# A change to a kernel

A Trainium2 kernel in raw Bass. Each change is traced through the code before it is run; then its result is given, and at the end why.

## The inputs

From the reference program:

~~~python
D_MODEL = 2048
BATCH = 1
SEQ = 512
DEPTH = 2
CHUNK = 64
HEAD_DIM = 64
D_MIX = D_MODEL
A_HEADS = (D_MIX // 2) // HEAD_DIM
A_WIDTH = A_HEADS * HEAD_DIM
A_LEFT_CHUNKS = 8
A_BAND = (A_LEFT_CHUNKS + 1) * CHUNK
MAX_REL_DIST = 128
B_HEADS = (D_MIX - A_WIDTH) // HEAD_DIM
B_WIDTH = B_HEADS * HEAD_DIM
B_KV_HEADS = max(1, B_HEADS // 8)
B_KV_WIDTH = B_KV_HEADS * HEAD_DIM
B_WINDOW = 128
B_BAND_CHUNKS = max(1, B_WINDOW // CHUNK)
B_BAND = B_BAND_CHUNKS * CHUNK
ROPE_THETA = 10000.0
EPS = 1e-6
NEG = -1e30
COL_SIZES = [A_WIDTH, A_WIDTH, A_WIDTH, A_WIDTH, B_WIDTH, B_KV_WIDTH, B_KV_WIDTH, B_WIDTH]
D_IN = sum(COL_SIZES)
SPLITS = [int(v) for v in np.cumsum(COL_SIZES)[:-1]]
kernel_name = "hybrid_chunked_relbias_swa_sink_gated"
_drawn_inputs = setup_inputs
def setup_inputs(seed: int = 0) -> dict:
    key = jax.random.key(seed)
    ks = jax.random.split(key, 8)
    x = jax.random.normal(ks[0], (BATCH, SEQ, D_MODEL), jnp.float32)
    norm_g = 1.0 + 0.02 * jax.random.normal(ks[1], (DEPTH, D_MODEL), jnp.float32)
    w_in = jax.random.normal(ks[2], (DEPTH, D_MODEL, D_IN), jnp.float32) * (D_MODEL ** -0.5)
    a_rel_bias = 0.1 * jax.random.normal(ks[3], (DEPTH, A_HEADS, 2 * MAX_REL_DIST + 1), jnp.float32)
    b_sinks = 0.5 * jax.random.normal(ks[4], (DEPTH, B_HEADS), jnp.float32)
    w_out = jax.random.normal(ks[5], (DEPTH, D_MIX, D_MODEL), jnp.float32) * (D_MIX ** -0.5)
    final_norm_g = 1.0 + 0.02 * jax.random.normal(ks[6], (D_MODEL,), jnp.float32)
    return {"x": x, "norm_g": norm_g, "w_in": w_in, "a_rel_bias": a_rel_bias,
            "b_sinks": b_sinks, "w_out": w_out, "final_norm_g": final_norm_g}
def setup_inputs(seed=0):
    import zlib
    import numpy as np
    out = dict(_drawn_inputs(seed))
    spreads = {}
    factors = {'norm_g': 8.0, 'a_rel_bias': 8.0, 'b_sinks': 8.0, 'final_norm_g': 2.79}
    for name, (base, spread) in spreads.items():
        noise = np.random.default_rng([zlib.crc32(name.encode()), seed]).standard_normal(out[name].shape)
        drawn = base * np.exp(spread * noise) if base else spread * noise
        out[name] = __import__('jax').numpy.asarray(drawn.astype(out[name].dtype))
    for name, factor in factors.items():
        out[name] = (out[name] * factor).astype(out[name].dtype)
    return out
~~~

## The kernel

This version passes the check below. Parts that the changes do not touch are left out, as marked.

~~~python
from contextlib import ExitStack
import numpy as np
import concourse.bass as bass
from concourse import mybir
F32 = mybir.dt.float32
F32R = mybir.dt.float32r
ALU = mybir.AluOpType
ACT = mybir.ActivationFunctionType
P = 128
SEQ = 512
D_MODEL = 2048
DEPTH = 2
HEAD_DIM = 64
CHUNK = 64
# ... lines 15 to 20 left out
SCALE = HEAD_DIM ** -0.5
NEG = -1e30
LOWEST = 3.0e38
KT = D_MODEL // P
QT = SEQ // P
PAIRS = A_WIDTH // P
PTS = 4
KC = KT // PTS
A_SLOTS = 4 * PAIRS
# ... lines 30 to 36 stand in the diff
STEPS_B = UNITS_B * E_B
# ... lines 38 to 44 stand in the diff
TURN_AT = 3
VALUES_AT = 5
TILES_B = (("q", 2), ("q", 3), ("g", 0), ("q", 4), ("q", 5), ("g", 1), ("q", 6), ("q", 7),
# ... lines 48 to 59 left out
ARENA = SEQ * 2 + 2 * PT_A
N_CONST = 6
def trunk(nc, xT, w, rb, sinks, gains, cos, sin, eye, flip, ext, xs, out):
    with ExitStack() as ctx:
# ... lines 64 to 67 left out
        def sem(name):
            return ctx.enter_context(nc.semaphore(name))
        act_hi = sb("act_hi", [P, KT, SEQ], F32R)
        act_lo = sb("act_lo", [P, KT, SEQ], F32R)
        xy = sb("xy", [P, KT, SEQ])
        w_raw = sb("w_raw", [P, 2, KT * P])
        w_hi = sb("w_hi", [P, 2, KT * P], F32R)
        w_lo = sb("w_lo", [P, 2, KT * P], F32R)
        strips = sb("strips", [P, 2, SEQ])
        arena = sb("arena", [P, ARENA], F32R)
        k_st = sb("k_st", [P, 2, 2, SEQ], F32R)
        v_st = sb("v_st", [P, 2048], F32R)
        probs = sb("probs", [P, 2, SEQ])
# ... lines 81 to 100 left out
        t_q, t_k, t_sw, t_ot, t_gate, t_graw, t_cos = (temp[:, i, :] for i in range(7))
        t_v = t_q
        res = [t_q, t_k]
# ... lines 104 to 116 left out
        ps_proj = [bank("ps_proj0"), bank("ps_proj1")]
        ps_s2 = ctx.enter_context(nc.psum_tensor("ps_s", [P, 2, SEQ], F32))
        ps_s = [ps_s2[:, 0, :], ps_s2[:, 1, :]]
        ps_t = [bank("ps_t0"), bank("ps_t1")]
        ps_o = [bank("ps_o0"), bank("ps_o1")]
# ... lines 122 to 128 left out
        w_in = [sem("w_in0"), sem("w_in1")]
# ... lines 130 to 133 left out
        first_done = sem("first_done")
        x_ready = sem("x_ready")
        x_stored = sem("x_stored")
        h_hi_done = sem("h_hi_done")
        h_lo_done = sem("h_lo_done")
        w_hi_done = sem("w_hi_done")
        w_lo_done = sem("w_lo_done")
        proj_done = sem("proj_done")
        rows_done = sem("rows_done")
        part_done = sem("part_done")
        proj_free = sem("proj_free")
# ... lines 145 to 179 left out
        y_lo_done = sem("y_lo_done")
        res_in = [sem("res_in0"), sem("res_in1")]
        s_low = sem("s_low")
# ... lines 183 to 188 stand in the diff
        carried = sem("carried")
        out_stored = sem("out_stored")
        rows_out = w_raw[:, :, :].rearrange("p b (k c) -> p (b k) c", c=SEQ // 2)
        w_v = w.rearrange("n p c -> (n p) c")
        block = ctx.enter_context(nc.Block())
        def tile0(L):
            return L * TILES
# ... lines 196 to 217 left out
        def chunk(c):
            return slice(c * KC * P, (c + 1) * KC * P)
# ... lines 220 to 225 left out
        def turned_views(pt, ps, e):
            i = e % QT
            first = pt[:, i * P:(i + 1) * P]
            dst = bass.AP(tensor=first.tensor, offset=first.offset,
                          ap=[list(first.ap[0]), [PT_STEP, i + 1], [1, P]])
            return dst, ps[:, 0:(i + 1) * P].rearrange("p (k c) -> p k c", c=P)
        def low_scores(n):
            out = []
            for j0, nj, keys in runs(n):
                src = ps_s2[:, j0:j0 + nj, :].rearrange("p j (r c) -> p j r c", r=2)[:, :, :, P:P + keys]
                dst = probs[:, n % 2, :].rearrange("p (j r c) -> p j r c", j=2, r=2)[:, j0:j0 + nj, :, 0:keys]
# ... lines 237 to 240 left out
        def out_cols(n, rows, h):
            cols = ps_o[n % 2][rows, :].rearrange("p (j r c) -> p r j c", j=2, r=2)
# ... lines 243 to 245 left out
        LAST = DEPTH - 1
        LAST_O = tile0(LAST) + IN_TILES
        LAST_PAIR = OUT_TILES - 2
        WIDE = ((0, 2), (2, 4), (6, 4), (10, 4))
        def tokens(h):
            return slice(h * SEQ // 2, (h + 1) * SEQ // 2)
        def half_bank(h, s):
# ... lines 253 to 258 stand in the diff
            return sq[0] if j % 4 == 2 else probs[:, 1, :]
        def sq_first_count(j):
            return j // 2 + 1 + (0 if j % 2 else KT // 2)
        def carry_wait(eng):
            eng.sem_inc(carried, 1)
        @block.sync
        def _(sp):
            def prefetch(T, s):
                sp.wait_ge(w_lo_done, T * PTS + (s + 1) * PTS)
                sp.dma_start(w_raw[:, s % 2, :], w_v[bass.ds(T * P + (s + 2) * P, P), :]).then_inc(w_in[s % 2], 16)
# ... lines 269 to 274 left out
            def swap(L, r, tile, src):
                sp.wait_ge(proj_free, tile + 1)
                carry_wait(sp)
                if r:
                    sp.wait_ge(rope_done, L * ROPES + r)
                    carry_wait(sp)
                for i in range(4):
                    sp.dma_start(t_sw[32 * i:32 * i + 32, :], src[32 * (i ^ 1):32 * (i ^ 1) + 32, :]).then_inc(swapped, 16)
            def load_residual(L, j, par):
                with sp.If(L < 1):
                    rows = xT[:, j, :] if isinstance(j, int) else xT[:, bass.ds(j, 1), :].rearrange("p o s -> p (o s)")
                    sp.dma_start(res[par], rows).then_inc(res_in[par], 16)
                with sp.If(L > 0):
                    sp.dma_start(res[par], xs[bass.ds(j * P, P), :]).then_inc(res_in[par], 16)
            def store_x(L, j):
# ... lines 290 to 295 stand in the diff
                k, n = X_FIRST[c], X_TILES[c]
                sp.dma_start(xy[:, k:k + n, :], xT[:, k:k + n, :]).then_inc(x_in[c], 16)
            for c in range(PTS):
# ... lines 299 to 318 left out
            with sp.Fori(0, DEPTH) as L:
# ... lines 320 to 340 left out
                sp.wait_ge(q_done, pair_b(L, PAIRS))
                carry_wait(sp)
                with sp.If(L > 0):
                    sp.wait_ge(x_stored, 16 * OUT_TILES)
                for s in range(2):
# ... lines 346 to 360 stand in the diff
                    sp.wait_ge(out_made, h * KT + k + n)
                    rows = rows_out[:, k:k + n, :] if h else xy[:, k:k + n, tokens(0)]
                    sp.dma_start(out[:, h, k:k + n, :], rows).then_inc(out_stored, 16)
            sp.wait_ge(out_stored, 16 * (len(stores[0]) + len(stores[1])))
            sp.wait_ge(x_stored, (DEPTH - 1) * 16 * OUT_TILES)
        @block.tensor
        def _(pe):
            def product(dst, n, k, start, stop):
                wh = w_hi[:, n % 2, k * P:(k + 1) * P]
# ... lines 370 to 373 left out
            def project(T, s, pt, ready=None, ps=None, count=None, split=None):
                ps = ps_proj[s % 2] if ps is None else ps
                for k in range(pt * KC, (pt + 1) * KC):
                    if k % KC == 0:
                        if split is None:
                            pe.wait_ge(w_lo_done, T * PTS + (s * PTS + k // KC + 1))
                        else:
                            pe.wait_ge(w_lo_second, split)
                    if ready is not None:
                        ready(k)
                    last = k == KT - 1
                    mm = product(ps[:, :], s, k, k == 0, last)
                    if last:
                        mm.then_inc(proj_done, 1)
                if count is not None:
                    mm.then_inc(count, 1)
# ... lines 390 to 497 left out
            def mean_square(L):
                pe.wait_ge(presum, L * 2 + 2)
                for t in range(QT):
                    mm = pe.matmul(ps_s[0][:, t:t + 1], acc[1][:, t * P:(t + 1) * P], ones_sb[:, 0:1],
                                   start=t == 0, stop=t == QT - 1, skip_group_check=True)
                mm.then_inc(ms_done, 1)
            def mean_square_half(h):
                sources = ((acc[1], presum, LAST * 2 + 3), (sq[0], half_sq, h * 2 + 1), (sq[1], half_sq, h * 2 + 2))
                for n, (src, ready, count) in enumerate(sources):
                    pe.wait_ge(ready, count)
                    for t in (2 * h, 2 * h + 1):
                        mm = pe.matmul(ps_s[0][:, t:t + 1], src[:, t * P:(t + 1) * P], ones_sb[:, 0:1],
                                       start=n == 0 and t == 2 * h, stop=n == 2 and t == 2 * h + 1, skip_group_check=True)
                mm.then_inc(ms_done, 1)
            def spread_half(h):
                pe.wait_ge(root_done, DEPTH + h + 1)
                for t in (2 * h, 2 * h + 1):
                    mm = pe.matmul(spread_bank(h)[:, t * P:(t + 1) * P], r_cols[:, t:t + 1].to_broadcast([P, P]),
                                   eye_sb[:, :], start=True, stop=True)
                mm.then_inc(spread_done, 1)
# ... lines 518 to 524 stand in the diff
                    wh = w_hi[:, s, k * P:(k + 1) * P]
                    pe.matmul(dst, wh, act_hi[:, k, tokens(h)], start=k == 0, stop=False)
                    pe.matmul(dst, wh, act_lo[:, k, tokens(h)], start=False, stop=False)
# ... lines 528 to 533 stand in the diff
                    mm = pe.matmul(ps_s[1][:, t * P:(t + 1) * P], r_cols[:, t:t + 1].to_broadcast([P, P]), eye_sb[:, :],
                                   start=True, stop=True)
                mm.then_inc(spread_done, 1)
            pe.sem_inc(proj_done, 1)
            pe.sem_inc(rows_done, PTS - 1)
            pe.wait_ge(const_set, N_SET)
            for _ in range(WARM):
                pe.matmul(ps_t[0][:, 0:P], rstd[:, 0:P], rstd[:, 0:P], start=True, stop=True)
            for L in range(DEPTH):
                T = tile0(L)
                for pt in range(PTS):
                    project(T, 0, pt, ready=lambda k: pe.wait_ge(h_lo_done, L * KT + (k + 1)),
                            count=first_done if pt < PTS - 1 else None)
                    project(T, 1, pt, ps=ps_o[1], split=L * PTS + (pt + 1))
                for s in (2, 3):
                    for pt in range(PTS):
                        project(T, s, pt, ps=ps_o[0] if s == 2 else None)
                        if s == 2 and pt == PTS - 2:
# ... lines 552 to 559 left out
                O = T + IN_TILES
                def y_ready(k):
                    pe.wait_ge(y_lo_done, L * KT + (k + 1))
                for pt in range(PTS):
                    for s in range(2):
                        attend_b(L, POINTS_B + pt * 2 + s)
                        if pt == 0:
# ... lines 567 to 577 stand in the diff
                        project_half(h, s, c)
                        if h == 1 and s == 0 and c == 0:
                            mean_square_half(0)
# ... lines 581 to 585 left out
        def _(act):
            def copy(dst, src, scale=1.0):
                return nc.scalar.activation(dst, src, ACT.Copy, scale=scale)
            def split_w(T, s, c, freed=None):
                if c == 0:
                    act.wait_ge(w_in[s % 2], T * 8 + ((s - s % 2) * 8 + 16))
                if freed is not None and c < PTS - 1:
                    act.wait_ge(freed[0], freed[1] + (c + 1))
                elif c == 0 or freed is not None:
                    act.wait_ge(proj_done, T + s)
                copy(w_hi[:, s % 2, chunk(c)], w_raw[:, s % 2, chunk(c)]).then_inc(w_hi_done, 1)
# ... lines 597 to 666 left out
            def half_out_b(L, n):
                act.wait_ge(o_done, out_b(L, n) + 1)
                for h in range(2):
                    last = copy(t_halves(n, slice(64 * h, 64 * h + 64)), out_cols(n, slice(64 - 64 * h, P - 64 * h), h))
# ... lines 671 to 692 left out
                if not scores:
                    other()
            def square(L, j, half, par):
# ... lines 696 to 701 stand in the diff
                        p = s * PTS + pt
                        attend(att, p, lambda: split_w(T, s + 1, pt))
                        if p == 1:
# ... lines 705 to 707 left out
            def duties(T, L, p, nxt):
                kind, g = nxt
                if kind in ("a", "a_first"):
                    if p == (8 if kind == "a" else 12):
                        hi_q(lambda: act.wait_ge(proj_free, T + 2), g)
# ... lines 713 to 751 left out
            with act.Fori(0, DEPTH) as L:
                T = tile0(L)
                load_table(1)
                for c in range(PTS):
# ... lines 756 to 762 left out
                    for k in range(c * KC, (c + 1) * KC):
# ... lines 764 to 767 left out
                        act.wait_ge(x_ready, L * KT + (k + 1))
# ... lines 769 to 772 left out
                    if c == 0:
                        with act.If(L > 0):
                            act.wait_ge(w_in[1], 8 * TILES + 16)
                    copy(w_hi[:, 1, chunk(c)], w_raw[:, 1, chunk(c)]).then_inc(w_hi_second, 1)
                    with act.If(L < 1):
                        squares_first((c * KC + 1, c * KC + 3))
# ... lines 779 to 784 stand in the diff
                with act.If(L < 1):
                    for c in range(PTS - 1):
                        act.wait_ge(first_done, c + 1)
                        split_first(2, c, 32)
                    squares_first((0, 2))
                    act.wait_ge(proj_done, 2)
# ... lines 791 to 802 left out
                O = T + IN_TILES
                rows = (rows_done, L * ROWS_LAYER + (PTS - 1))
# ... lines 805 to 825 left out
                def last_weights(point):
                    if point == 56:
                        hi_ys(4, 8)
                    if 57 <= point < 60:
                        split_w(O, 1, point - 56, rows)
                        hi_ys(8 + (point - 57) * 2, 10 + (point - 57) * 2)
                    if point == 60:
                        hi_ys(14, 16)
                    if 60 <= point < 63:
                        split_w(O, 2, point - 60, parts)
# ... lines 836 to 856 stand in the diff
                for s in range(2):
                    if h == 0:
                        act.wait_ge(acc_done[s], DEPTH * (KT // 2 - s) + KT // 2 - 1)
                    act.wait_ge(half_ready, h * 2 + s + 1)
                    nc.scalar.activation(sq[s][:, tokens(h)], xy[:, LAST_PAIR + s, tokens(h)], ACT.Square).then_inc(half_sq, 1)
                if h == 0:
                    act.wait_ge(sq_done, DEPTH * KT + LAST_PAIR)
                act.wait_ge(ms_done, DEPTH + h + 1)
# ... lines 865 to 871 left out
        def _(dve):
            def low(dst, src, hi, scale=None):
                if scale is None:
                    return nc.vector.tensor_tensor(dst, src, hi, ALU.subtract)
                return nc.vector.scalar_tensor_tensor(out=dst, in0=src, scalar=scale, in1=hi, op0=ALU.mult,
                                                      op1=ALU.subtract)
            def split_w(T, s, c):
                dve.wait_ge(w_hi_done, T * PTS + (s * PTS + c + 1))
                low(w_lo[:, s % 2, chunk(c)], w_raw[:, s % 2, chunk(c)],
                    w_hi[:, s % 2, chunk(c)].bitcast(F32)).then_inc(w_lo_done, 1)
            def take(T, s, dst, scale=1.0, ps=None):
                dve.wait_ge(proj_done, T + (s + 2))
                nc.vector.scalar_tensor_tensor(out=dst, in0=(ps or ps_proj[s % 2])[:, :], scalar=scale, in1=rstd[:, :],
                                               op0=ALU.mult, op1=ALU.mult).then_inc(proj_free, 1)
# ... lines 886 to 1032 left out
            def duties(T, L, p, nxt):
                kind, g, v = nxt
                if p == PTS and kind == "a":
                    take(T, 0, t_graw, 0.5)
                if kind == "a_first":
                    if p == 12:
                        dve.wait_ge(ext_out, 16)
                        take(T, 0, t_graw, 0.5)
                        take(T, 1, t_q, ps=ps_o[1])
                        take(T, 2, t_k, ps=ps_o[0])
                    if p == 13:
                        lo_q(g)
                    if p == 14:
                        lo_k(v)
                if kind == "a":
                    if p == 8:
                        take(T, 1, t_q)
# ... lines 1050 to 1077 left out
            def phase_b(L, T, points, split):
                B = T + (A_SLOTS + 4)
                for point in points:
# ... lines 1081 to 1084 left out
                    elif point % PTS == 0 and point <= POINTS_B:
                        s = point // PTS - 1
                        kind, b = TILES_B[s]
# ... lines 1088 to 1098 left out
                    if point % PTS == 1 and 1 < point <= POINTS_B + 1:
                        kind, b = TILES_B[point // PTS - 1]
# ... lines 1101 to 1104 left out
            def residual(L, j, half, par, n):
                dve.wait_ge(proj_done, n + 2)
                dve.wait_ge(res_in[par], (L * (OUT_TILES // 2) + half) * 16 + 16)
                nc.vector.tensor_tensor(xy_tile(j), ps_proj[par][:, :], res[par], ALU.add
# ... lines 1109 to 1120 stand in the diff
                nc.vector.tensor_tensor(acc[1], acc[1], acc[0], ALU.add).then_inc(presum, 1)
                dve.wait_ge(sq_done, L * KT + KT)
                dve.wait_ge(presum, L * 2 + 1)
                nc.vector.tensor_tensor(acc[1], acc[1], sq[1], ALU.add).then_inc(presum, 1)
            def sums_first(js):
                for j in js:
                    sum_odd(0, j, j // 2, sq_first(j), sq_first_count(j))
# ... lines 1128 to 1135 left out
            def sum_odd(L, j, half, src=sq[1], count=None):
                dve.wait_ge(sq_done, L * KT + (j + 1) if count is None else count)
                if isinstance(half, int) and half == 0:
                    nc.vector.tensor_copy(acc[1], src).then_inc(acc_done[1], 1)
                else:
                    dve.wait_ge(acc_done[1], L * (KT // 2 - 1) + half)
                    nc.vector.tensor_tensor(acc[1], acc[1], src, ALU.add).then_inc(acc_done[1], 1)
# ... lines 1143 to 1152 left out
            nc.vector.memset(strips[64:P, :, SEQ - CHUNK:SEQ], NEG).then_inc(const_set, 1)
            with dve.Fori(0, DEPTH) as L:
                T = tile0(L)
                for c in range(PTS):
                    with dve.If(L < 1):
                        split_w(0, 0, c)
# ... lines 1159 to 1165 stand in the diff
                    dve.wait_ge(w_hi_second, L * PTS + (c + 1))
                    low(w_lo[:, 1, chunk(c)], w_raw[:, 1, chunk(c)],
                        w_hi[:, 1, chunk(c)].bitcast(F32)).then_inc(w_lo_second, 1)
                    with dve.If(L < 1):
                        sums_first(j for j in (c * KC + 1, c * KC + 3) if j < KT - 1)
                dve.wait_ge(w_lo_second, L * PTS + PTS)
                dve.sem_inc(w_lo_done, PTS)
# ... lines 1173 to 1207 left out
                O = T + IN_TILES
# ... lines 1209 to 1220 left out
                def last_weights(point):
                    if point == 56:
                        lo_ys(4, 8)
                    if 57 <= point < 60:
                        split_w(O, 1, point - 56)
                        lo_ys(8 + (point - 57) * 2, 10 + (point - 57) * 2)
                    if point == 60:
                        lo_ys(14, 16)
                    if 60 <= point < 63:
# ... lines 1230 to 1250 stand in the diff
                nc.vector.tensor_tensor(xy[:, LAST_PAIR + s, tokens(h)], half_bank(h, s)[:, tokens(h)], res[s][:, tokens(h)],
                                        ALU.add).then_inc(half_ready, 1)
            def root_half(h):
                dve.wait_ge(sqrt_done, DEPTH + h + 1)
                nc.vector.reciprocal(r_cols[:, 2 * h:2 * h + 2], r_cols[:, 2 * h:2 * h + 2]).then_inc(root_done, 1)
                dve.wait_ge(spread_done, DEPTH + h + 1)
            def finish_scaled(k, n):
                dve.wait_ge(scaled, k + n)
                rows = xy[:, k:k + n, tokens(1)]
                spread = spread_bank(1)[:, tokens(1)]
                spread = bass.AP(tensor=spread.tensor, offset=spread.offset, ap=[list(spread.ap[0]), [0, n], [1, SEQ // 2]])
                nc.vector.tensor_tensor(rows_out[:, k:k + n, :], rows, spread, ALU.mult).then_inc(out_made, n)
            def finish(h, ks):
                for k in ks:
                    if k >= LAST_PAIR:
                        dve.wait_ge(half_ready, h * 2 + k - LAST_PAIR + 1)
                    row = xy[:, k, tokens(h)]
# ... lines 1268 to 1274 stand in the diff
                    sum_odd(DEPTH, LAST_PAIR - 1, OUT_TILES // 2 - 2)
            dve.wait_ge(acc_done[0], DEPTH * (KT // 2) + KT // 2 - 1)
            dve.wait_ge(acc_done[1], DEPTH * (KT // 2 - 1) + KT // 2 - 1)
            nc.vector.tensor_tensor(acc[1], acc[1], acc[0], ALU.add).then_inc(presum, 1)
            residual_half(0, 0)
            residual_half(0, 1)
            root_half(0)
            finish(0, range(0, 6))
            residual_half(1, 0)
# ... lines 1284 to 1292 stand in the diff
        @block.gpsimd
        def _(pool):
            def sum_even(L, j, half, src=sq[0], count=None):
                pool.wait_ge(sq_done, L * KT + (j + 1) if count is None else count)
                if isinstance(half, int) and half == 0:
                    carry_wait(pool)
                    nc.gpsimd.tensor_copy(acc[0], src).then_inc(acc_done[0], 1)
                else:
                    pool.wait_ge(acc_done[0], L * (KT // 2) + half)
                    nc.gpsimd.tensor_tensor(acc[0], acc[0], src, ALU.add).then_inc(acc_done[0], 1)
# ... lines 1303 to 1333 left out
def tile_columns():
# ... lines 1335 to 1339 left out
    cols = []
    for u in range(PAIRS):
        cols += [base + u * P for base in (ag, aq, ak, av)]
    cols += [bk, bq, bq + P, bv]
    cols += [(bq if kind == "q" else bg) + b * P for kind, b in TILES_B]
    return cols
def kernel(**inputs):
# ... lines 1347 to 1358 stand in the diff
        "xT": np.ascontiguousarray(np.asarray(x)[0].T.reshape(KT, P, SEQ).transpose(1, 0, 2)),
        "w": w,
        "rb": np.ascontiguousarray(np.asarray(inputs["a_rel_bias"]).reshape(-1, REL)[:, ::-1]),
        "sinks": np.ascontiguousarray(np.asarray(inputs["b_sinks"]).reshape(-1, 2).T),
        "gains": np.ascontiguousarray(gains.reshape((DEPTH + 1) * KT, P).T),
# ... lines 1364 to 1372 left out
    xs = nc.dram_tensor("xs", (D_MODEL, SEQ), F32, kind="Internal").ap()
# ... lines 1374 to 1377 left out
~~~

## The check

Each version is built for the chip and then run in the instruction-level simulator with its race detector on. The run must end, and the outputs must be finite and agree with the reference within bounds. A version can fail by a data race, a semaphore race, a deadlock, NaN or inf, wrong values, a read of memory that it has not written, or a refusal by the build. The simulator fills memory that was never written with NaN and refuses most reads of bytes that still belong to an earlier tile. The race detector takes semaphore waits and drains, with what follows from them, as order. Queue order serves between TensorE's matmuls and transposes, except in the row-tile case below; on another engine it does not order a compute instruction's write after an earlier compute instruction's read, whatever the distance. It also counts as data races, when nothing orders them, two engines on one PSUM bank and 32-partition quadrant, reads included; two matmuls from different row tiles of one tiling mode into one bank and quadrant; and two Pool instructions in which different Q7 cores both read or both write the same 16 partitions, the cores being counted from each operand's start partition. A wait on an engine's compute instruction covers its earlier compute instructions. Most reads of SBUF or PSUM bytes last written under another tensor's name are refused, padding included.

## Change 1, to the kernel above

~~~diff
--- before.py
+++ after.py
@@ -30,7 +30,6 @@
 IN_TILES = (4 * A_WIDTH + 2 * B_WIDTH + 2 * KV_WIDTH) // P
 OUT_TILES = D_MODEL // P
 TILES = IN_TILES + OUT_TILES
-W_PAD = 2
 E_A = 8
 UNITS_B = PAIRS // 2
 E_B = 4
@@ -38,7 +37,14 @@
 E_LAYER = PAIRS * E_A + STEPS_B
 V_LAYER = PAIRS + 1
 ROPES = PAIRS + 1
-ROWS_LAYER = OUT_TILES // 2 * (PTS - 1)
+ROWS_LAYER = 2 * (PTS - 1)
+SUM_FIRST = 2
+SUM_END = (OUT_TILES // 2, OUT_TILES // 2 - 1)
+SUM_K = 4
+CHUNKS = (("s", 0), ("s", 1), ("p", 0), ("s", 2), ("p", 1), ("s", 3), ("p", 2), ("p", 3))
+BLOCKS = 7 * P
+PLAIN = 4 * P
+W11, W12, S3, W22, S1, S2, S4 = range(7)
 PV_A = (6, 11)
 TURN_A = tuple(range(2, 2 + E_A))
 SCORES_B = (2, 5, 8, 11, 15, 18, 21, 24, 28, 31, 34, 37, 41, 44, 47, 50)
@@ -183,6 +189,15 @@
         sink_copied = sem("sink_copied")
         out_made = sem("out_made")
         half_done = sem("half_done")
+        sum_in = [sem(f"sum_in{i}") for i in range(2)]
+        plain_in = [sem(f"plain_in{i}") for i in range(4)]
+        w_summed = sem("w_summed")
+        multiplied = sem("multiplied")
+        y_summed = sem("y_summed")
+        y_sum_hi = sem("y_sum_hi")
+        y_sum_lo = sem("y_sum_lo")
+        p1_copied = sem("p1_copied")
+        p_summed = sem("p_summed")
         half_ready = sem("half_ready")
         half_sq = sem("half_sq")
         scaled = sem("scaled")
@@ -253,6 +268,28 @@
             return (ps_t if h else ps_proj)[s]
         def spread_bank(h):
             return ps_o[0] if h else ps_s[1]
+        raw_f, hi_f, lo_f = (t[:, :, :].rearrange("p b c -> p (b c)") for t in (w_raw, w_hi, w_lo))
+        k_f = k_st[:, :, :, :].rearrange("p a h c -> p (a h c)")
+        def nth(L, o):
+            return sum(SUM_END[l] - SUM_FIRST for l in range(L)) + o - SUM_FIRST
+        def place(i):
+            kind, n = CHUNKS[i]
+            if kind == "s":
+                return slice(n % 2 * BLOCKS, (n % 2 + 1) * BLOCKS)
+            return slice(2 * BLOCKS + n * PLAIN, 2 * BLOCKS + (n + 1) * PLAIN)
+        def block_of(buf, n, b):
+            first = n % 2 * BLOCKS + b * P
+            return buf[:, first:first + P]
+        def y_sum(part, j):
+            i, r = divmod(j, 2)
+            buf = (k_f, v_st, arena, arena)[i]
+            first = (2048 if i == 3 else 0) + (part * 2 + r) * SEQ
+            return buf[:, first:first + SEQ]
+        def sum_banks(o):
+            return (ps_proj, ps_t) if o % 2 else (ps_o, ps_s)
+        def left_right(b):
+            return b[:, 0:SEQ // 2], b[:, SEQ // 2:SEQ]
+        w1, w2, u_sum = probs[:, 0, :], probs[:, 1, :], t_cos[:, 0:SEQ // 2]
         def sq_first(j):
             if j % 2:
                 return sq[1] if j % 4 == 3 else probs[:, 0, :]
@@ -290,6 +327,44 @@
                 with sp.If(L < DEPTH - 1):
                     sp.wait_ge(x_ready, L * KT + (j + (KT + 1)))
                     sp.dma_start(xs[bass.ds(j * P, P), :], xy_tile(j)).then_inc(x_stored, 16)
+            def exchange(l, o):
+                for s in range(2):
+                    j = 2 * o + s
+                    sp.wait_ge(x_ready, (l + 1) * KT + j - 1)
+                    sp.dma_start(res[s], xs[j * P:(j + 1) * P, :] if l else xT[:, j, :]).then_inc(res_in[s], 16)
+                    if l < LAST:
+                        sp.dma_start(xs[(j - 2) * P:(j - 1) * P, :], xy[:, j - 2, :]).then_inc(x_stored, 16)
+            def load_place(l, o, i, lows):
+                n = tile0(l) + IN_TILES + 2 * o
+                sp.wait_ge(w_lo_done, (n - 2) * PTS + lows)
+                kind, c = CHUNKS[i]
+                first = place(i).start
+                sp.dma_start(raw_f[:, first:first + PLAIN], w[n + (kind == "p")][:, c * PLAIN:(c + 1) * PLAIN]
+                             ).then_inc((sum_in[c % 2] if kind == "s" else plain_in[c]), 16)
+            def load_out(l):
+                exchange(l, 1)
+                for o in range(SUM_FIRST, SUM_END[l]):
+                    if o > SUM_FIRST:
+                        exchange(l, o - 1)
+                    order = (((0, 4), (1, 4), (2, 8), (4, 8), (6, 8), (7, 8)) if o == SUM_FIRST else
+                             ((2, 3), (0, 4), (4, 5), (1, 6), (6, 7), (7, 8)))
+                    for i, lows in order:
+                        load_place(l, o, i, lows)
+                    for par in range(2):
+                        sp.sem_inc(w_in[par], 16)
+                    load_place(l, o, 3, 9)
+                    load_place(l, o, 5, 10)
+                exchange(l, SUM_END[l] - 1)
+                n = tile0(l) + IN_TILES + 2 * SUM_END[l]
+                for s, lows in ((0, 6), (1, 8)):
+                    sp.wait_ge(w_lo_done, (n - 2) * PTS + lows)
+                    sp.dma_start(w_raw[:, s, :], w[n + s]).then_inc(w_in[s], 16)
+                if l < LAST:
+                    for j in (OUT_TILES - 2, OUT_TILES - 1):
+                        sp.wait_ge(x_ready, (l + 1) * KT + j + 1)
+                        sp.dma_start(xs[j * P:(j + 1) * P, :], xy[:, j, :]).then_inc(x_stored, 16)
+                else:
+                    exchange(l, OUT_TILES // 2 - 1)
             def load_chunk(n, c):
                 sp.dma_start(w_raw[:, n % 2, chunk(c)], w[n][:, chunk(c)]).then_inc(w_first[n][c], 16)
             def load_x(c):
@@ -346,15 +421,11 @@
                     load_residual(L, s, s)
                 for s in range(2):
                     prefetch(T + IN_TILES, s)
-                with sp.Fori(1, OUT_TILES // 2) as o:
-                    for s in range(2):
-                        sp.wait_ge(x_ready, L * KT + (o * 2 + (s + KT - 1)))
-                        carry_wait(sp)
-                        load_residual(L, o * 2 + s, s)
-                        store_x(L, o * 2 + (s - 2))
-                        prefetch(T + (o * 2 + IN_TILES), s)
-                for s in range(2):
-                    store_x(L, OUT_TILES - 2 + s)
+                carry_wait(sp)
+                with sp.If(L < LAST):
+                    load_out(0)
+                with sp.If(L > 0):
+                    load_out(LAST)
             stores = ([(k, 2) for k in range(0, KT, 2)], WIDE + ((LAST_PAIR, 2),))
             for h in range(2):
                 for k, n in stores[h]:
@@ -518,7 +589,7 @@
             def project_half(h, s, c):
                 if h == 0:
                     if c == 0:
-                        pe.wait_ge(x_ready, LAST * KT + KT + LAST_PAIR - 1 + s)
+                        pe.wait_ge(x_ready, LAST * KT + KT + LAST_PAIR - 2)
                     pe.wait_ge(w_lo_done, (LAST_O + LAST_PAIR + s) * PTS + c + 1)
                 dst = half_bank(h, s)[:, tokens(h)]
                 for k in range(c * KC, (c + 1) * KC):
@@ -528,6 +599,55 @@
                     mm = pe.matmul(dst, w_lo[:, s, k * P:(k + 1) * P], act_hi[:, k, tokens(h)], start=False, stop=k == KT - 1)
                 if c == PTS - 1:
                     mm.then_inc(half_done, 1)
+            def sum_products(L, o, n):
+                (c1, c2), (pa, pb) = sum_banks(o)
+                (c11, c12), (c21, _) = left_right(c1), left_right(c2)
+                (p1, p6), (p5, p7) = left_right(pa), left_right(pb)
+                y_hi = [left_right(act_hi[:, 2 * n + r, :]) for r in range(2)]
+                y_lo = [left_right(act_lo[:, 2 * n + r, :]) for r in range(2)]
+                t_hi = [left_right(y_sum(0, 2 * n + r)) for r in range(2)]
+                t_lo = [left_right(y_sum(1, 2 * n + r)) for r in range(2)]
+                products = ((p1, W11, y_hi[0][0], y_lo[0][0]), (c11, W12, y_hi[1][0], y_lo[1][0]),
+                            (c12, S4, y_hi[1][1], y_lo[1][1]), (c21, W22, t_hi[1][0], t_lo[1][0]),
+                            (p5, S1, t_hi[0][0], t_lo[0][0]), (p6, S2, t_hi[1][1], t_lo[1][1]),
+                            (p7, S3, t_hi[0][1], t_lo[0][1]))
+                for dst, b, hi, lo in products:
+                    first = n == 0 and b in (W11, W12, W22, S1)
+                    wh = block_of(hi_f, n, b)
+                    mm = pe.matmul(dst, wh, hi, start=first, stop=False, skip_group_check=True)
+                    if b == W11 and n == SUM_K - 1 and o == OUT_TILES // 2 - 1:
+                        mm.then_inc(rows_done, 1)
+                    pe.matmul(dst, wh, lo, start=False, stop=False, skip_group_check=True)
+                    mm = pe.matmul(dst, block_of(lo_f, n, b), hi, start=False, stop=n == SUM_K - 1 and dst is not c11,
+                                   skip_group_check=True)
+                mm.then_inc(multiplied, 1)
+            def plain_products(L, o, i, j):
+                (c1, c2), _ = sum_banks(o)
+                first = place(i).start
+                for r, dst in enumerate((c1[:, :], c2[:, :])):
+                    for k in range(2):
+                        row = 2 * SUM_K + 2 * j + k
+                        cols = slice(first + (2 * r + k) * P, first + (2 * r + k + 1) * P)
+                        mm = pe.matmul(dst, hi_f[:, cols], act_hi[:, row, :], start=False, stop=False, skip_group_check=True)
+                        if j == 3 and k == 0 and o == OUT_TILES // 2 - 1:
+                            mm.then_inc(rows_done, 1)
+                        pe.matmul(dst, hi_f[:, cols], act_lo[:, row, :], start=False, stop=False, skip_group_check=True)
+                        mm = pe.matmul(dst, lo_f[:, cols], act_hi[:, row, :], start=False, stop=j == 3 and k == 1,
+                                       skip_group_check=True)
+                if j < 3:
+                    mm.then_inc(multiplied, 1)
+                else:
+                    mm.then_inc(proj_done, 2)
+            def sum_pair(L, o):
+                pe.wait_ge(x_ready, (L + 1) * KT + 2 * o - 2)
+                for i, (kind, n) in enumerate(CHUNKS):
+                    if kind == "s" and o == SUM_FIRST:
+                        pe.wait_ge(y_sum_lo, (L * SUM_K + n + 1) * 2)
+                    pe.wait_ge(w_lo_done, (tile0(L) + IN_TILES + 2 * o) * PTS + i + 1)
+                    if kind == "s":
+                        sum_products(L, o, n)
+                    else:
+                        plain_products(L, o, i, n)
             def spread(L):
                 pe.wait_ge(root_done, L + 1)
                 for t in range(QT):
@@ -567,11 +687,12 @@
                             wait_bank(O, s)
                         project(O, s, pt, ready=y_ready if s == 0 else None,
                                 count=part_done if s == 0 and pt < PTS - 1 else None)
-                with pe.Fori(1, OUT_TILES // 2 - (L == LAST)) as o:
-                    for s in range(2):
-                        pe.wait_ge(x_ready, L * KT + (o * 2 + (KT + s - 1)))
-                        for pt in range(PTS):
-                            project(O + o * 2, s, pt, count=rows_done if s == 1 and pt < PTS - 1 else None)
+                for s in range(2):
+                    pe.wait_ge(x_ready, L * KT + (KT + s + 1))
+                    for pt in range(PTS):
+                        project(O + 2, s, pt)
+                for o in range(SUM_FIRST, SUM_END[L]):
+                    sum_pair(L, o)
             for h in range(2):
                 for s in range(2):
                     for c in range(PTS):
@@ -696,6 +817,47 @@
                 act.wait_ge(x_ready, L * KT + (j + 1))
                 act.wait_ge(acc_done[par], L * (KT // 2 - par) + half)
                 nc.scalar.activation(sq[par], xy_tile(j), ACT.Square).then_inc(sq_done, 1)
+            def hi_y_sums(L, first, last):
+                for n in range(first, last):
+                    act.wait_ge(y_summed, (L * SUM_K + n + 1) * 4)
+                    for j in (2 * n, 2 * n + 1):
+                        copy(y_sum(0, j), xy[:, j, :]).then_inc(y_sum_hi, 1)
+            def hi_place(l, o, i):
+                kind, n = CHUNKS[i]
+                if kind == "s":
+                    act.wait_ge(w_summed, (nth(l, o) * SUM_K + n + 1) * 4)
+                else:
+                    act.wait_ge(plain_in[n], (nth(l, o) + 1) * 16)
+                if i < 3 and o == SUM_FIRST:
+                    act.wait_ge(proj_done, tile0(l) + IN_TILES + 2 * o + (i == 2))
+                elif i in (0, 1):
+                    act.wait_ge(multiplied, nth(l, o - 1) * 7 + (4, 6)[i])
+                elif i in (3, 5):
+                    act.wait_ge(multiplied, nth(l, o) * 7 + (1 if i == 3 else 2))
+                copy(hi_f[:, place(i)], raw_f[:, place(i)]).then_inc(w_hi_done, 1)
+            def out_sums(l):
+                square(l + 1, 2, 1, 0)
+                hi_y_sums(l, 3, 4)
+                for i in range(2):
+                    hi_place(l, SUM_FIRST, i)
+                for o in range(SUM_FIRST, SUM_END[l]):
+                    if o > SUM_FIRST:
+                        square(l + 1, 2 * o - 2, o - 1, 0)
+                    square(l + 1, 2 * o - 1, o - 1, 1)
+                    for i in range(2 if o == SUM_FIRST else 3, len(CHUNKS)):
+                        hi_place(l, o, i)
+                    if o + 1 < SUM_END[l]:
+                        hi_place(l, o + 1, 0)
+                    act.wait_ge(x_ready, (l + 1) * KT + 2 * o)
+                    act.wait_ge(multiplied, nth(l, o) * 7 + 6)
+                    copy(w1[:, 0:SEQ // 2], sum_banks(o)[1][0][:, 0:SEQ // 2]).then_inc(p1_copied, 1)
+                    if o + 1 < SUM_END[l]:
+                        hi_place(l, o + 1, 1)
+                        hi_place(l, o + 1, 2)
+                n = tile0(l) + IN_TILES + 2 * SUM_END[l]
+                act.wait_ge(w_in[0], n * 8 + 16)
+                for c in range(PTS):
+                    copy(w_hi[:, 0, chunk(c)], w_raw[:, 0, chunk(c)]).then_inc(w_hi_done, 1)
             def unit(T, L, att, nxt):
                 for s in range(4):
                     for pt in range(PTS):
@@ -779,6 +941,7 @@
                 act.wait_ge(w_hi_second, L * PTS + PTS)
                 act.sem_inc(w_hi_done, PTS)
                 with act.If(L > 0):
+                    square(L, KT - 2, KT // 2 - 1, 0)
                     square(L, KT - 1, KT // 2 - 1, 1)
                     for pt in range(PTS):
                         split_w(T, 2, pt, (first_done, L * (PTS - 1)))
@@ -836,21 +999,24 @@
                 phase_b(L, T, [POINTS_B], lambda point: None)
                 for point in range(POINTS_B, POINTS_B + 7):
                     last_weights(point)
+                hi_y_sums(L, 0, 1)
                 split_w(O, 2, PTS - 1, parts)
                 square(L + 1, 0, 0, 0)
-                def out_pair(o):
-                    for s in range(2):
-                        for pt in range(PTS):
-                            split_w(O + o * 2, s + 1, pt)
-                            if pt == 0:
-                                square(L + 1, o * 2 + (s - 1), o + (s - 1), 1 - s)
-                with act.Fori(1, OUT_TILES // 2 - 1) as o:
-                    out_pair(o)
+                hi_y_sums(L, 1, 2)
+                for pt in range(PTS):
+                    split_w(O + 2, 1, pt)
+                    if pt == 0:
+                        square(L + 1, 1, 0, 1)
+                hi_y_sums(L, 2, 3)
+                carry_wait(act)
                 with act.If(L < LAST):
-                    out_pair(OUT_TILES // 2 - 1)
+                    out_sums(0)
+                with act.If(L > 0):
+                    out_sums(LAST)
             for pt in range(PTS):
                 split_w(LAST_O + LAST_PAIR, 1, pt)
                 if pt == 0:
+                    square(DEPTH, LAST_PAIR - 2, OUT_TILES // 2 - 2, 0)
                     square(DEPTH, LAST_PAIR - 1, OUT_TILES // 2 - 2, 1)
             nc.scalar.activation(scrap[:, 0:1], eps_sb[:, :], ACT.Sqrt)
             for h in range(2):
@@ -1109,12 +1275,91 @@
                                         ).then_inc(x_ready, 1)
                 dve.wait_ge(x_ready, L * KT + (KT + 1 + j))
                 dve.sem_inc(proj_free, 1)
-            def last_residual(L):
-                dve.wait_ge(proj_done, tile0(L) + 1)
-                dve.wait_ge(res_in[1], L * (OUT_TILES // 2 * 16))
-                nc.vector.tensor_tensor(xy[:, KT - 1, :], ps_proj[1][:, :], res[1], ALU.add).then_inc(x_ready, 1)
-                dve.wait_ge(x_ready, L * KT + KT)
-                dve.sem_inc(proj_free, 1)
+            def sum_y(L, n):
+                dve.wait_ge(y_lo_done, L * KT + (2 * n + 2))
+                y11, y12 = left_right(xy[:, 2 * n, :])
+                y21, y22 = left_right(xy[:, 2 * n + 1, :])
+                done = (L * SUM_K + n) * 4
+                nc.vector.tensor_tensor(y11, y12, y11, ALU.subtract).then_inc(y_summed, 1)
+                dve.wait_ge(y_summed, done + 1)
+                nc.vector.tensor_tensor(y12, y22, y12, ALU.subtract).then_inc(y_summed, 1)
+                dve.wait_ge(y_summed, done + 2)
+                nc.vector.tensor_tensor(y22, y22, y11, ALU.subtract).then_inc(y_summed, 1)
+                dve.wait_ge(y_summed, done + 3)
+                nc.vector.tensor_tensor(y21, y21, y22, ALU.subtract).then_inc(y_summed, 1)
+            def lo_y_sums(L, n):
+                for j in (2 * n, 2 * n + 1):
+                    dve.wait_ge(y_sum_hi, L * (2 * SUM_K) + (j + 1))
+                    low(y_sum(1, j), xy[:, j, :], y_sum(0, j).bitcast(F32)).then_inc(y_sum_lo, 1)
+            def sum_w(l, o, n):
+                done = (nth(l, o) * SUM_K + n) * 4
+                dve.wait_ge(sum_in[n % 2], (nth(l, o) * 2 + n // 2 + 1) * 16)
+                b = [block_of(raw_f, n, i) for i in range(7)]
+                nc.vector.tensor_tensor(b[S1], b[S3], b[W22], ALU.add).then_inc(w_summed, 1)
+                dve.wait_ge(w_summed, done + 1)
+                nc.vector.tensor_tensor(b[S2], b[S1], b[W11], ALU.subtract).then_inc(w_summed, 1)
+                nc.vector.tensor_tensor(b[S3], b[W11], b[S3], ALU.subtract).then_inc(w_summed, 1)
+                dve.wait_ge(w_summed, done + 3)
+                nc.vector.tensor_tensor(b[S4], b[W12], b[S2], ALU.subtract).then_inc(w_summed, 1)
+            def lo_place(l, o, i):
+                dve.wait_ge(w_hi_done, (tile0(l) + IN_TILES + 2 * o) * PTS + i + 1)
+                low(lo_f[:, place(i)], raw_f[:, place(i)], hi_f[:, place(i)].bitcast(F32)).then_inc(w_lo_done, 1)
+            def sum_of_products(l, o):
+                (p1, p6), (p5, p7) = (left_right(b) for b in sum_banks(o)[1])
+                done = nth(l, o) * 6
+                dve.wait_ge(p1_copied, nth(l, o) + 1)
+                nc.vector.tensor_tensor(u_sum, p6, w1[:, 0:SEQ // 2], ALU.add).then_inc(p_summed, 1)
+                dve.wait_ge(p_summed, done + 1)
+                nc.vector.tensor_tensor(w2[:, 0:SEQ // 2], p7, u_sum, ALU.add).then_inc(p_summed, 1)
+                nc.vector.tensor_tensor(w1[:, SEQ // 2:SEQ], p5, u_sum, ALU.add).then_inc(p_summed, 1)
+                dve.wait_ge(p_summed, done + 2)
+                nc.vector.tensor_tensor(w2[:, SEQ // 2:SEQ], p5, w2[:, 0:SEQ // 2], ALU.add).then_inc(p_summed, 1)
+                for s, rows in enumerate((w1, w2)):
+                    dve.wait_ge(p_summed, done + 3 + s)
+                    dve.wait_ge(res_in[s], (l * (OUT_TILES // 2) + o + 1) * 16)
+                    nc.vector.tensor_tensor(rows, rows, res[s], ALU.add).then_inc(p_summed, 1)
+            def add_products(l, o):
+                dve.wait_ge(proj_done, tile0(l) + IN_TILES + 2 * o + 3)
+                for s, rows in enumerate((w1, w2)):
+                    dve.wait_ge(p_summed, nth(l, o) * 6 + 5 + s)
+                    nc.vector.tensor_tensor(xy[:, 2 * o + s, :], sum_banks(o)[0][s][:, :], rows, ALU.add).then_inc(x_ready, 1)
+                dve.wait_ge(x_ready, (l + 1) * KT + 2 * o + 2)
+                dve.sem_inc(proj_free, 2)
+            def out_sums(l):
+                O = tile0(l) + IN_TILES
+                residual(l, 2, 1, 0, O + 2)
+                sum_y(l, 3)
+                lo_y_sums(l, 3)
+                sum_w(l, SUM_FIRST, 0)
+                sum_w(l, SUM_FIRST, 1)
+                lo_place(l, SUM_FIRST, 0)
+                lo_place(l, SUM_FIRST, 1)
+                for o in range(SUM_FIRST, SUM_END[l]):
+                    if o == SUM_FIRST:
+                        residual(l, 3, 1, 1, O + 3)
+                        lo_place(l, o, 2)
+                        sum_w(l, o, 2)
+                    else:
+                        add_products(l, o - 1)
+                    lo_place(l, o, 3)
+                    sum_w(l, o, 3)
+                    lo_place(l, o, 4)
+                    sum_odd(l + 1, 2 * o - 1, o - 1)
+                    for i in range(5, len(CHUNKS)):
+                        lo_place(l, o, i)
+                    if o + 1 < SUM_END[l]:
+                        sum_w(l, o + 1, 0)
+                        lo_place(l, o + 1, 0)
+                        sum_w(l, o + 1, 1)
+                    sum_of_products(l, o)
+                    if o + 1 < SUM_END[l]:
+                        lo_place(l, o + 1, 1)
+                        lo_place(l, o + 1, 2)
+                        sum_w(l, o + 1, 2)
+                n = O + 2 * SUM_END[l]
+                for c in range(PTS):
+                    dve.wait_ge(w_hi_done, n * PTS + c + 1)
+                    low(w_lo[:, 0, chunk(c)], w_raw[:, 0, chunk(c)], w_hi[:, 0, chunk(c)].bitcast(F32)).then_inc(w_lo_done, 1)
             def presum_squares(L):
                 dve.wait_ge(acc_done[0], L * (KT // 2) + KT // 2)
                 dve.wait_ge(acc_done[1], L * (KT // 2 - 1) + (KT // 2 - 1))
@@ -1159,7 +1404,7 @@
                     for k in range(c * KC, (c + 1) * KC):
                         if k == KT // 2:
                             with dve.If(L > 0):
-                                last_residual(L)
+                                add_products(0, OUT_TILES // 2 - 1)
                         dve.wait_ge(h_hi_done, L * KT + (k + 1))
                         low(act_lo[:, k, :], xy[:, k, :], act_hi[:, k, :].bitcast(F32),
                             gain_sb[:, bass.ds(L * KT + k, 1)]).then_inc(h_lo_done, 1)
@@ -1230,21 +1475,25 @@
                         split_w(O, 2, point - 60)
                 phase_b(L, T, range(POINTS_B), weights)
                 phase_b(L, T, range(POINTS_B, POINTS_B + 7), last_weights)
+                sum_y(L, 0)
+                lo_y_sums(L, 0)
+                sum_y(L, 1)
                 residual(L, 0, 0, 0, O)
                 split_w(O, 2, PTS - 1)
-                def out_pair(o):
-                    for s in range(2):
-                        for pt in range(PTS):
-                            if pt == 0:
-                                residual(L, o * 2 + (s - 1), o + (s - 1), 1 - s, O + (o * 2 + (s - 1)))
-                            split_w(O + o * 2, s + 1, pt)
-                            if pt == 1 and s == 0:
-                                sum_odd(L + 1, o * 2 - 1, o - 1)
-                out_pair(1)
-                with dve.Fori(2, OUT_TILES // 2 - 1) as o:
-                    out_pair(o)
+                residual(L, 1, 0, 1, O + 1)
+                lo_y_sums(L, 1)
+                for pt in range(PTS):
+                    split_w(O + 2, 1, pt)
+                    if pt == 0:
+                        sum_y(L, 2)
+                    if pt == 1:
+                        sum_odd(L + 1, 1, 0)
+                lo_y_sums(L, 2)
+                carry_wait(dve)
                 with dve.If(L < LAST):
-                    out_pair(OUT_TILES // 2 - 1)
+                    out_sums(0)
+                with dve.If(L > 0):
+                    out_sums(LAST)
             def residual_half(h, s):
                 dve.wait_ge(half_done, h * 2 + s + 1)
                 dve.wait_ge(res_in[s], DEPTH * (OUT_TILES // 2) * 16)
@@ -1268,7 +1517,7 @@
                     nc.vector.scalar_tensor_tensor(out=rows_out[:, k, :] if h else row, in0=row, scalar=gain_sb[:, DEPTH * KT + k:DEPTH * KT + k + 1],
                                                    in1=spread_bank(h)[:, tokens(h)], op0=ALU.mult, op1=ALU.mult
                                                    ).then_inc(out_made, 1)
-            residual(LAST, LAST_PAIR - 1, OUT_TILES // 2 - 2, 1, LAST_O + LAST_PAIR - 1)
+            add_products(LAST, OUT_TILES // 2 - 2)
             for pt in range(PTS):
                 split_w(LAST_O + LAST_PAIR, 1, pt)
                 if pt == 1:
@@ -1284,9 +1533,6 @@
             finish(0, range(6, KT))
             residual_half(1, 1)
             root_half(1)
-            for n in range(2):
-                dve.wait_ge(w_in[n], (DEPTH * TILES // 2 + 1) * 16)
-            carry_wait(dve)
             for k, n in WIDE:
                 finish_scaled(k, n)
             finish(1, (LAST_PAIR, LAST_PAIR + 1))
@@ -1347,12 +1593,16 @@
     import concourse.bacc as bacc
     from concourse.bass_utils import run_bass_kernel_spmd
     x, w_in, w_out = inputs["x"], inputs["w_in"], inputs["w_out"]
-    w = np.zeros((DEPTH * TILES + W_PAD, P, KT * P), w_in.dtype)
+    w = np.zeros((DEPTH * TILES, P, KT * P), w_in.dtype)
     for layer in range(DEPTH):
         for n in range(TILES):
             src = (w_in[layer][:, tile_columns()[n]:tile_columns()[n] + P] if n < IN_TILES
                    else w_out[layer][:, (n - IN_TILES) * P:(n - IN_TILES + 1) * P])
             w[layer * TILES + n] = np.asarray(src).reshape(KT, P, P).transpose(1, 0, 2).reshape(P, KT * P)
+        for o in range(SUM_FIRST, SUM_END[layer]):
+            cols = np.asarray(w_out[layer])[:, 2 * o * P:(2 * o + 2) * P]
+            cols = cols.reshape(KT // 2, 2, P, 2, P).transpose(2, 0, 3, 1, 4).reshape(P, 2, KT * P)
+            w[layer * TILES + IN_TILES + 2 * o:layer * TILES + IN_TILES + 2 * o + 2] = cols.transpose(1, 0, 2)
     gains = np.concatenate([np.asarray(inputs["norm_g"]), np.asarray(inputs["final_norm_g"])[None]])
     cos, sin = tables()
     arrays = {
~~~

### Trace

1. Hunks in order:
- Constants: `W_PAD` goes, `ROWS_LAYER` 24 → 6, `SUM_END` = (8, 7), the chunk order, seven-block places.
- Nine semaphore names added.
- Helpers: flat views of `w_raw`, `w_hi`, `w_lo`; `y_sum` in `k_st`, `v_st`, `arena`; `sum_banks`; `w1`/`w2` in `probs`; `u_sum` in `t_cos`.
- SP: `exchange`, `load_place`, `load_out` replace the residual/prefetch loop.
- PE: `project_half` waits for one count less; `sum_products`, `plain_products`, `sum_pair`; pair 1 stays plain, later pairs use sums.
- ACT: y-sum copies, `hi_place`, `out_sums`; `square(L, KT - 2, ...)` moves into the next layer.
- DVE: `last_residual` becomes `add_products(0, 7)` at k == 8; `sum_y`, `sum_w`, `sum_of_products`, `out_sums`; the tail's `w_in` waits go.
- Host: the `w` columns of the sum pairs are rearranged.

2. Is the algebra right? The host order per row pair is (s, r), giving W11, W12, W21 (in the S3 slot), W22. `sum_w` makes S1 = W21+W22, S2 = S1-W11, S3 = W11-W21, S4 = W12-S2. `sum_y` leaves y12-y11, y22-y12, y22-T1 and y21-T2, the last being the negated T4. So c21 receives minus P4, and u = P1+P6, u+P7, u+P5, u+P7+P5 are Winograd's sums. It is correct.

3. PSUM flags. `first` holds for W11 (left of pa), W12 (c1), W22 (c2) and S1 (pb) at n = 0. The PSUM page of the Trainium skill says such a matmul clears the bits of the whole bank on its quadrants and later ones overwrite where the bit is clear. c12, p6, p7 and the right half of c2 follow the clearing matmul of their bank, so each overwrites on its first write and then adds. Good.

4. Weight places: s0 0–895, s1 896–1791, p0 1792–2303, p1 to 2815, p2 to 3327, p3 to 3839, inside 4096. At o = 2 the loads of places 0 and 1 wait for 4 lows (slot 0 free), the others for 8. s2 waits for 9, s3 for 10. For o = 3, lows 3, 4, 5, 6, 7, 8 match the last user of each place. On `w_hi`, i = 0 waits for `multiplied` 4 (s2), i = 1 for 6 (s3), i = 3 for 1, i = 5 for 2; p places are covered by later counts of the in-order PE. No early overwrite there.

5. `rows_done`: three increments per layer were issued before these pairs, and 3 at start. At o = 7 there come W11 of n = 3, then r = 0 and r = 1 of p3. Values 7, 8, 9 release 2048–2559, 2560–3071, 3072–3583. By 9 the r = 0 columns 3328–3583 are read. The waits at the start of the next layer are in lines left out.

6. `w_in` compensation: `sp.sem_inc(w_in[par], 16)` follows waits for all eight lows, so earlier loads have landed. Tile 66 then needs 66*8+16 = 544, which is 34 even tiles of 16. It agrees.

7. DVE rewriting `xy`: does `residual(L, 0, ...)` overwrite row 0 before `low(y_sum(1, 0), xy[:, 0, :], ...)` has read it? `sum_y(L, 1)` stands between and waits for its own `y_summed`, an instruction after that read. Rows 2, 3 are covered by `sum_y(L, 2)`, rows 4, 5 by `sum_y(l, 3)`, rows 6, 7 by `sum_w`. Ordered each time.

8. P banks. ACT copies P1 after `multiplied` 6 (all four sum chunks), DVE waits for `p1_copied`, and plain products touch only the C banks. `sum_pair(o)` waits for x_ready (L+1)*16+2o-2: for o = 4 that is six tiles, so `add_products(2)` has read `ps_o`. For o = 3, four tiles, so `residual` 2 and 3 have left `ps_proj`. Inside a layer the banks are safe.

9. What of the last pair of layer 0? `SUM_END[0]` is 8, so the last o is 7, odd, and `sum_banks(7)` gives C = `(ps_proj[0], ps_proj[1])`. The reader is `add_products(0, OUT_TILES // 2 - 1)`, which DVE reaches only in layer 1 under `if k == KT // 2`, after the lows of k = 0..7 have raised `h_lo_done`.

10. What does PE do meanwhile? After `sum_pair(0, 7)` it goes to L = 1, T = 66: `project(T, 0, pt, ready=lambda k: pe.wait_ge(h_lo_done, L * KT + (k + 1)), ...)`. No `ps` is passed, so `ps = ps_proj[s % 2]` is `ps_proj[0]`. Its waits are `w_lo_done` ≥ 265 (raised at the end of `out_sums(0)`) and `h_lo_done` ≥ 17, raised by DVE's low of k = 0. Then `product(ps[:, :], s, k, k == 0, last)` starts with `k == 0`, clearing the bits and overwriting.

11. Does anything put the read first? The printed body of `project` has no `x_ready` or `proj_free` wait, and the loop head goes from `T = tile0(L)` directly to it. Of x_ready, row 0 of `h` needs only 17, raised by `residual(0, 0, ...)` long before. DVE's program order makes it worse: `h_lo_done` 17 comes eight rows before `add_products`, which waits for nothing of PE's beyond `proj_done` of pair 7, and PE has passed that already. So k = 0..7 of tile 66 may write `ps_proj[0]` while C1 of pair 7 is still unread, and indeed PE is free to do so on every schedule.

12. The old `last_residual` read only `ps_proj[1]`, tile 15; tile 14 was taken in `out_pair(7)`. Tile 1 of the next layer goes to `ps_o[1]`, so `ps_proj[1]` stayed intact. The new call adds the `ps_proj[0]` half to the delayed read, and nothing moved the projection to another bank.

13. Remaining places. `x_ready` of tile 14 is also delayed; the added `square(L, KT - 2, ...)` keeps the order of `sq_done`. `res_in` reaches 16 loads per parity. `t_cos` as scratch: whether it must survive is in lines left out. Step 4's slot 0 reuse for tile 66 is covered by `multiplied` 6 at o = 7.

14. Forecast: PE's write of `ps_proj[0]` for tile 66 and DVE's read of pair 7's first C bank are unordered, the same bank and quadrants on two engines. The race detector should report this as a data race; the wrong tile 14 that would follow ranks after it. No other fault was found in the printed lines.

Verdict before the run: it fails with a data race (chance of passing: 4 in 100).

### Result

The version failed with a data race.

~~~text
PsumBankConflict: PSUM bank conflict (core 0): DVE READ(ps_proj0) and the earlier PE WRITE(ps_proj0) both use PSUM bank 0, partitions 0-31, and nothing orders them: the earlier instruction is PE instruction #4065 and engine DVE is only synchronized with PE instructions through #4053.
Prior Instruction I-3933 :  PE Matmult out=[dt.float32@ps_proj0_set:[[512, 128], [1, 512]]] in=[dt.float32r@act_hi_set+1536:[[8192, 128], [1, 512]], dt.float32r@w_lo_set+384:[[4096, 128], [1, 128]]] start_tensor_calc=False stop_tensor_calc=False tile_size=(128, 128) tile_position=(0, 0)  update:S[first_done]++1
Current Instruction I-8848 : DVE TensorTensor wait:S[p_summed]>=35 out=[dt.float32@xy_set+7168:[[8192, 128], [1, 512]]] in=[dt.float32@ps_proj0_set:[[512, 128], [1, 512]], dt.float32@probs_set:[[1024, 128], [1, 512]]] op=AluOpType.add  update:S[x_ready]++1
~~~

## Trying a fix

Steps 9 to 12 found it: I-8848, waiting for p_summed 35 = 5*6+5, is `add_products(0, 7)` reading `ps_proj[0]`; I-3933, with `first_done`, is the next layer's tile 0. Exchanging C and P banks for pair 7 leaves `ps_proj` read early and `ps_t` unused until `h_lo_done` 32.

~~~diff
--- before.py
+++ after.py
@@ -287,4 +287,6 @@
             return buf[:, first:first + SEQ]
         def sum_banks(o):
+            if o == OUT_TILES // 2 - 1:
+                return ps_t, ps_proj
             return (ps_proj, ps_t) if o % 2 else (ps_o, ps_s)
         def left_right(b):
~~~

Pair 7 enters after x_ready 28, so pair 5 has left all four banks. `sum_of_products` reads `ps_proj` before `w_lo_done` 265, for which tile 66 waits. The late read of `ps_t` precedes `h_lo_done` 32, which PE needs for the last part of tile 66, before any left-out PE line of the layer. All users follow `sum_banks`, and no count changes. The risk is a second fault in layer 1 that the first hid, such as one around `t_cos`. Chance of passing: 73 in 100.

The patched version passed the check.

The run confirms that exchanging pair 7's banks clears the data race and that no second fault shows in layer 1; the patched version was not run on a chip. The patch cures the fault: `add_products` now reads `ps_t`, which the early projection does not write. It adds no wait and gives up no overlap and no part of the change. `SUM_END[1]` is 7, so layer 1 has no sum pair 7; its delayed pair 6 reads `ps_o`, while `project_half` writes `ps_proj` and `ps_t`.

## Why change 1 failed

The deciding rule, that two engines on one PSUM bank and quadrant must be ordered, reads included, comes from the check. Before the change `out_pair` took tile 14 in the old layer, which protected the next layer's use of that bank.

A chip can be harmed too (not run): the first matmul can overwrite the unread sums, and the Trainium skill's PSUM page makes an overlap a hardware error.

The trace in hindsight. Steps 9 to 11 decided it and hold: the reader at `k == KT // 2`, the default bank, and waits that DVE satisfies before the read. The message confirms the reader, the bank and the missing order; it does not show the two counts of step 10. Step 1 is false in "`project_half` waits for one count less": the old count ended in `LAST_PAIR - 1 + s`, the new one in `LAST_PAIR - 2`, so it is one less for s = 0 and two less for s = 1. Recounting 544, 265, the place bounds and the 16 loads per parity finds no error. Step 5's three earlier `rows_done` increments and step 13's `t_cos` rest on left-out lines; the patched version, which changes only the banks of pair 7, settles both for the simulator.

To carry over. When a change delays the read of a PSUM bank into the next loop trip, list every access of another engine to the same bank and quadrants that could meet it, reads included, and find for each what orders it against the delayed read. For a later write, a count that the reader raised before the delayed read does not serve.
